# A change to a kernel

A Trainium2 kernel in raw Bass. Each change is traced through the code before it is run; then its result is given, and at the end why.

## The inputs

From the reference program:

~~~python
D_MODEL = 1024
BATCH = 1
SEQ = 512
DEPTH = 1
S5_GROUP = 16
S5_WIDTH = D_MODEL // 2
S5_GROUPS = S5_WIDTH // S5_GROUP
S5_STATE = 64
S5_DT_MIN = 0.001
S5_DT_MAX = 0.1
GLA_HEADS = 4
GLA_VAL_WIDTH = D_MODEL // 2
GLA_DV = GLA_VAL_WIDTH // GLA_HEADS
GLA_DK = GLA_DV // 2
GLA_KEY_WIDTH = GLA_HEADS * GLA_DK
GLA_GATE_RANK = 16
GLA_TAU = 16.0
GLA_CHUNK = 64
D_FF = ((8 * D_MODEL // 3 + 255) // 256) * 256
EPS = 1e-6
IN_SIZES = (S5_WIDTH, GLA_KEY_WIDTH, GLA_KEY_WIDTH, GLA_VAL_WIDTH, GLA_VAL_WIDTH,
            GLA_GATE_RANK, D_MODEL, D_MODEL)
IN_COLS = sum(IN_SIZES)
_first_inputs = first_inputs
_narrow_inputs = first_inputs
LRU_WIDTH = D_MODEL * 5 // 4
LRU_HEADS = 10
LRU_HEAD_DIM = LRU_WIDTH // LRU_HEADS
LRU_C = 8.0
LRU_CONV = 4
POOL_WIDTH = D_MODEL
POOL_WINDOWS = (2, 4, 8, 16)
POOL_GROUPS = len(POOL_WINDOWS)
POOL_GROUP_DIM = POOL_WIDTH // POOL_GROUPS
N_BRANCHES = 2
IN_WIDTH = LRU_WIDTH + POOL_WIDTH + N_BRANCHES * D_MODEL
FFN_CONV = 3
def setup_inputs(seed=0):
    out = dict(first_inputs(seed))
    for name, value in second_inputs(seed + 1).items():
        if name != "x":
            out[name + "_2"] = value
    return out
def setup_inputs(seed=0):
    import zlib
    import numpy as np
    out = dict(_drawn_inputs(seed))
    spreads = {}
    factors = {'s5_glu_b': 3.228,
     'g_mix_2': 8.0,
     'w_in_2': 8.0,
     'b_gate_2': 64.0,
     'conv_a_w_2': 64.0,
     'conv_a_b_2': 64.0,
     'wa_f_2': 64.0,
     'ba_f_2': 64.0,
     'wx_f_2': 64.0,
     'bx_f_2': 64.0,
     'lam_f_2': 64.0,
     'wa_b_2': 64.0,
     'ba_b_2': 64.0,
     'wx_b_2': 64.0,
     'bx_b_2': 64.0,
     'lam_b_2': 64.0,
     'w_pool_2': 8.0,
     'b_pool_2': 64.0,
     'pool_scale_2': 8.0,
     'p_a_2': 64.0,
     'p_b_2': 8.0,
     'w_out_2': 8.0,
     'g_ffn_2': 8.0,
     'w_up_2': 8.0,
     'conv_f_w_2': 8.0,
     'conv_f_b_2': 64.0,
     'w_down_2': 8.0}
    for name, (base, spread) in spreads.items():
        noise = np.random.default_rng([zlib.crc32(name.encode()), seed]).standard_normal(out[name].shape)
        drawn = base * np.exp(spread * noise) if base else spread * noise
        out[name] = __import__('jax').numpy.asarray(drawn.astype(out[name].dtype))
    for name, factor in factors.items():
        out[name] = (out[name] * factor).astype(out[name].dtype)
    return out
~~~

## The kernel

This version passes the check below. Parts that the changes do not touch are left out, as marked.

~~~python
import numpy as np
import concourse.bass as bass
from concourse import mybir
from contextlib import ExitStack
F32 = mybir.dt.float32
F32R = mybir.dt.float32r
U32 = mybir.dt.uint32
ALU = mybir.AluOpType
ACT = mybir.ActivationFunctionType
P = 128
S = 512
D = 1024
KD = D // P
FF = 2816
EPS = 1e-6
HALVES = (12, 10)
assert sum(HALVES) * P == FF
UNIT = 2048
# ... lines 19 to 32 left out
PAIRS = S // P
M1 = {"s5": 0, "k": 2, "q": 3, "v": 4, "r": 6, "gs": 8, "gg": 12, "pgla": 16, "glu": 20,
      "ps5": 22, "wout": 26}
M1_UNITS = 30
# ... lines 37 to 42 stand in the diff
EDGE = max(WINDOWS) // 2
M2 = {"ua": (0, 1, 2, 3, 4), "ub": (5, 6, 7, 8), "gb": (9, 10, 12, 13), "wp": (11,),
      "pb": (14, 15, 16, 17), "ga": (18, 19, 20, 21), "pa": tuple(range(22, 30)), "wout": (30, 31, 32, 33)}
M2_UNITS = 34
# ... lines 47 to 52 left out
    at = head_step(h)
    return M2["wp"][0] + 1 + at // KD, at % KD
def unit_begins(i):
    at = KD * (i - M2["wp"][0] - 1)
# ... lines 57 to 59 left out
class Tally:
    def __init__(self, sem):
        self.sem, self.base, self.local, self.turn, self.per = sem, 0, 0, None, 0
    def step(self, by=1):
        self.local += by
        return self.value()
# ... lines 66 to 70 left out
    before = [t.base + t.local for t in tallies]
# ... lines 72 to 83 left out
    before = [t.base + t.local for t in tallies]
# ... lines 85 to 96 left out
    at, out = 0, {}
    for name, width in names_widths:
# ... lines 99 to 101 left out
VECS, N_VECS = columns([("ffn1_norm", 8), ("mix_norm", 8), ("ffn2_norm", 8), ("final_norm", 8),
# ... lines 103 to 110 left out
def build(nc, A, out):
    ctx = ExitStack()
    with ctx:
        def sem(name):
            return ctx.enter_context(nc.semaphore(name))
        top = [16512]
        def put(name, shape, dt=F32, at=None):
            size = 4 * int(np.prod(shape[1:]))
            if at is None:
                at, top[0] = top[0], top[0] + -(-size // 32) * 32
            t = nc.alloc_sbuf_tensor_at(name, shape, dt, offset=at)
            return t
        vec = put("vec", [P, N_VECS])
# ... lines 124 to 136 left out
        whi = [put(f"whi{i}", [P, UNIT], F32R) for i in range(2)]
        wlo = [put(f"wlo{i}", [P, UNIT], F32R) for i in range(2)]
# ... lines 139 to 142 left out
        uhi = put("uhi", [P, KD, S], F32R)
        ulo = put("ulo", [P, KD, S], F32R)
        region = top[0]
        x = put("x", [P, KD, S])
        hhi = put("hhi", [P, max(HALVES), S], F32R)
        hlo = put("hlo", [P, max(HALVES), S], F32R)
        sil = put("sil", [P, 2, S])
        ht = put("ht", [P, 2, S])
        cva = put("cva", [P, 2, S])
        cvb = put("cvb", [P, 2, S])
        inv_first = put("inv_first", [P, S], at=region + 110 * 1024)
        top[0] = region + 112 * 1024
        assert top[0] <= 229344
        def at_kb(kb):
            return region + int(kb * 1024)
        acc_2 = put("acc_2", [P, S], at=at_kb(80))
# ... lines 159 to 164 stand in the diff
        turn_s = put("turn_s", [P, S], at=at_kb(96))
        turn_c = put("turn_c", [P, S], at=at_kb(98))
        turn_q = put("turn_q", [P, S], at=at_kb(100))
# ... lines 168 to 229 left out
        bank = [ctx.enter_context(nc.psum_tensor(f"bank{i}", [P, S], F32)) for i in range(4)]
        xb_all = ctx.enter_context(nc.psum_tensor("xb", [P, 4, S], F32))
        DB = [bank[0:2], bank[2:4]]
# ... lines 233 to 238 stand in the diff
        piece_lo = sem("piece_lo")
        first_hi = sem("first_hi")
        first_sq = sem("first_sq")
# ... lines 242 to 244 left out
        w_hi = sem("w_hi")
        w_lo = sem("w_lo")
        pe_done = sem("pe_done")
        evac = [sem("evac0"), sem("evac1")]
# ... lines 249 to 252 left out
        h_ready = sem("h_ready")
        acc_ready = sem("acc_ready")
# ... lines 255 to 258 left out
        spread = sem("spread")
        u_ready = sem("u_ready")
# ... lines 261 to 352 left out
        widths = ffn_widths + 16 * [UNIT] + 10 * [4 * 2 * P] + 4 * [UNIT] + ffn_widths \
# ... lines 354 to 356 left out
        def _(sp):
            def load(nb, it, src, width):
                if not (isinstance(it, int) and nb + 2 * it < 2):
                    sp.wait_ge(w_lo, nb - 1 + 2 * it)
                sp.dma_start(raw[nb % 2][:, 0:width], src).then_inc(raw_landed[nb % 2], 16)
# ... lines 362 to 382 left out
            def drive_from_dram():
                sp.wait_ge(trig_out, 16 * 8)
                sp.dma_start(drive_all[:, STEP5 - 1, :, :], A["b_rows"]).then_inc(drive_in, 16)
# ... lines 386 to 391 left out
            def read_from_dram():
                sp.wait_ge(drive_out, 16 * 4)
                sp.dma_start(c_in[:, :, :, :], A["c_states"]).then_inc(read_in, 16)
                sp.dma_start(b_in[:, :, :, :], A["b_states"]).then_inc(read_in, 16)
# ... lines 396 to 402 left out
            def low_from_dram():
                sp.wait_ge(read_ready, 1)
                sp.dma_start(low_raw[:, :], A["win1_alow"]).then_inc(low_in, 16)
# ... lines 406 to 424 left out
            def mixer1(nb):
# ... lines 426 to 435 left out
                for i in range(M1_UNITS):
                    load(nb + i, 0, src[i], src[i].shape[-1])
                    if i == 2:
                        sp.wait_ge(pe_done, nb)
# ... lines 440 to 453 left out
            def mixer2(nb):
                sent = 0
                for i in range(M2_UNITS):
                    name, u = M2_KIND[i]
                    src = A[name + "2"][u]
# ... lines 459 to 463 left out
                    while sent < HEADS and head_slot(sent)[0] <= i - 1:
# ... lines 465 to 468 left out
                        sp.dma_start(wg[sent % 2][:, :, :], A["wg2"][sent]).then_inc(wg_in[sent % 2], 16)
                        sent += 1
                    if i == M2["wout"][1]:
                        sp.wait_ge(pe_done, nb + M2["pa"][-1] + 1)
# ... lines 473 to 479 stand in the diff
                    sp.dma_start(raw[0][:, cols], src[:, cols]).then_inc(piece_in[q], 16)
                    sp.dma_start(x[:, 2 * q + 1, :], A["xT"][(2 * q + 1) * P:(2 * q + 2) * P, :])\
                        .then_inc(x_in[2 * q + 1], 16)
            def late_loads():
                sp.dma_start(vec[:, KD:], A["vec"][:, KD:]).then_inc(vec_in, 16)
                sp.dma_start(aup[:, :], A["aup"]).then_inc(aup_in, 16)
                sp.dma_start(lam_row[:, :, :], A["lam_rows"]).then_inc(row_in, 16)
            ffn1(A["up1"], (A["down1a"], A["down1b"]))
            mixer1(FFN_UNITS)
            nb = FFN_UNITS + M1_UNITS
            ffn(nb, A["up2"], (A["down2a"], A["down2b"]))
            mixer2(nb + FFN_UNITS)
            nb += FFN_UNITS + M2_UNITS
            ffn(nb, A["up3"], (A["down3a"], A["down3b"]))
            for t in range(2):
                tok = slice(t * S // 2, (t + 1) * S // 2)
# ... lines 496 to 501 left out
        def _(pool):
            steps = Tally(pool_step)
            def then(ins):
                ins.then_inc(pool_step, 1)
                pool.wait_ge(pool_step, steps.step())
            norms = Tally(rt_ready)
            def inverse_root(width=4, at=0):
                pool.wait_ge(rt_ready, norms.step())
                pool.tensor_tensor(out=nstat[:, at:at + width], in0=nstat[:, at:at + width],
                                   in1=nstat[:, 8:8 + width], op=ALU.pow).then_inc(rs_ready, 1)
# ... lines 512 to 548 left out
        def _(act):
            def high(nb, it, width):
                s = nb % 2
                act.wait_ge(raw_landed[s], 16 * (nb // 2 + s) + 16 * it)
                if not (isinstance(it, int) and nb + 2 * it < 2):
                    act.wait_ge(pe_done, nb - 1 + 2 * it)
                act.activation(whi[s][:, 0:width], raw[s][:, 0:width], ACT.Copy).then_inc(w_hi, 1)
            steps = Tally(act_step)
            def then(ins):
                ins.then_inc(act_step, 1)
                act.wait_ge(act_step, steps.step())
            def small5():
# ... lines 561 to 563 left out
                act.activation(v5[:, 0, :], vec[:, VECS["log_dt"]:VECS["log_dt"] + T5], ACT.Exp).then_inc(s5_exp, 1)
# ... lines 565 to 585 left out
            def keep_taps():
                act.wait_ge(taps_done, 1)
                act.activation(taps[:, :, :], XB[2], ACT.Copy).then_inc(taps_kept_in, 1)
            def mixer1(nb):
                widths = 16 * [UNIT] + 10 * [4 * 2 * P] + 4 * [UNIT]
# ... lines 591 to 613 left out
                def keep_o(p):
# ... lines 615 to 618 left out
                    act.activation(ut[:, 1, :], XB[3][:, :], ACT.Square).then_inc(o_kept, 1)
# ... lines 620 to 641 left out
                def glu(u):
                    i = M1["glu"] + u
                    act.wait_ge(pe_done, nb + i + 1)
# ... lines 645 to 669 left out
            def mixer2(nb):
# ... lines 671 to 678 left out
                def lru_functions(h):
# ... lines 680 to 694 left out
                    for n, func, dst, ready in ((1, ACT.Exp, lru_a, lru_exp), (0, ACT.Tanh, lru_v, lru_th)):
# ... lines 696 to 699 left out
                        last.then_inc(ready, 1)
# ... lines 701 to 725 left out
            def gate_tile(nb, func):
                s = nb % 2
                act.wait_ge(gate_in, n_gates.step())
                act.activation(sil[:, s, :], cva[:, s, :], func).then_inc(act_tile, 1)
            n_halves = Tally(conv_half)
            def middle_taps(nb, turns, m):
                s = nb % 2
                for half, dst in ((0, cva), (1, cvb)):
                    if half:
                        act.wait_ge(evac[s], nb // 2 + turns)
                    else:
                        act.wait_ge(conv_half, n_halves.step())
# ... lines 738 to 741 left out
            def ffn(nb, func, taps=False):
                for h, tiles in enumerate(HALVES):
                    def up_turn(it):
                        alone = isinstance(it, int)
# ... lines 746 to 751 left out
                    def down_turn(it):
                        for j in range(2):
                            late = taps and j and isinstance(it, int) and it == 0
                            if not late:
                                high(nb + j, it, tiles * P)
                            if isinstance(it, int) and it == 0:
# ... lines 758 to 767 left out
            def ffn1(func):
                jobs = {(0, 3): small5, (0, 5): lambda: turn_sines(0), (0, 7): lambda: turn_sines(1),
                        (0, 9): lambda: turn_sines(2), (0, 11): lambda: turn_sines(3),
                        (0, 12): row_dt, (0, 16): row_angles, (1, 12): keep_taps}
                nb = 0
                for h, tiles in enumerate(HALVES):
# ... lines 774 to 784 stand in the diff
                            gate_tile(nb + i, func)
                        if (h, i) in jobs:
# ... lines 787 to 792 stand in the diff
                act.wait_ge(gain_kept, 1)
                for k in range(KD):
                    act.wait_ge(x_in[k], 16)
                    act.activation(uhi[:, k, :], x[:, k, :], ACT.Identity, scale=first_gain[:, k:k + 1])\
                        .then_inc(first_hi, 1)
                    if k % 2 == 0:
                        q = k // 2
                        cols = slice(q * S, (q + 1) * S)
# ... lines 801 to 808 stand in the diff
            nb = FFN_UNITS + M1_UNITS
            ffn(nb, ACT.Silu)
            mixer2(nb + FFN_UNITS)
            nb += FFN_UNITS + M2_UNITS
            ffn(nb, ACT.Gelu_apprx_tanh, taps=True)
        @block.tensor
        def _(pe):
            def product(dst, w, cols, hi, lo, first, last):
                wh, wl = w[0][:, cols], w[1][:, cols]
# ... lines 818 to 827 stand in the diff
                    for job in between.get(k, ()):
# ... lines 829 to 836 stand in the diff
                                       hi[:, k, :], lo[:, k, :], k == 0, k == K - 1)
                last.then_inc(pe_done, 1)
            nacc = Tally(acc_ready)
            n_root = Tally(rs_ready)
            def sum_squares(accs=(acc,)):
                pe.wait_ge(acc_ready, nacc.step())
                for n, a in enumerate(accs):
                    for c in range(4):
                        last = pe.matmul(XB[0][:, 4 * n + c:4 * n + c + 1], a[:, c * P:(c + 1) * P],
                                         ones[:, 0:1], start=True, stop=True)
                last.then_inc(sums_out, 1)
            def root_columns(to, at, width=4):
                for c in range(width):
                    last = pe.matmul(XB[to][:, c * P:(c + 1) * P],
# ... lines 851 to 853 left out
            def spread_roots():
                pe.wait_ge(rs_ready, n_root.step())
                root_columns(1, 0).then_inc(spread, 1)
            def spread_two():
                pe.wait_ge(rs_ready, n_root.step())
                pe.wait_ge(roots_made, 1)
# ... lines 860 to 866 stand in the diff
            hs = [0]
            def build_taps():
                pe.wait_ge(read_ready, STEP5 + 1)
                for j in range(T5):
                    m, rows = j // 4, slice(F5 * (j % 4), F5 * (j % 4 + 1))
                    for part in range(2):
                        last = pe.matmul(XB[2][rows, m * P:(m + 1) * P], b_in[:, part, j, :],
                                         read_all[:, 0:STEP5, part, j, :], start=part == 0, stop=part == 1)
                last.then_inc(taps_done, 1)
            def last_pair(nb, tiles):
                for t in range(2):
                    tok = slice(t * S // 2, (t + 1) * S // 2)
                    for j in range(2):
                        s = (nb + j) % 2
                        if t == 0:
                            pe.wait_ge(w_lo, nb + j + 1)
                            pe.wait_ge(evac[s], (nb + j) // 2)
                        for k in range(tiles):
# ... lines 885 to 890 left out
                            last = product(DB[s][t][:, 0:S // 2], (whi[s], wlo[s]), slice(k * P, (k + 1) * P),
                                           hhi[:, k, tok], hlo[:, k, tok], k == 0, k == tiles - 1)
# ... lines 893 to 896 left out
            def half_sums(t, src, ready, tally):
                pe.wait_ge(ready, tally.step())
                for c in range(2 * t, 2 * t + 2):
                    at = c if src is acc else 4 + c
                    last = pe.matmul(XB[2 * t][:, at:at + 1], src[:, c * P:(c + 1) * P], ones[:, 0:1],
                                     start=True, stop=True)
                last.then_inc(sums_out, 1)
            def half_spread(t):
                pe.wait_ge(rs_ready, n_root.step())
                for c in range(2 * t, 2 * t + 2):
                    last = pe.matmul(XB[2 * t + 1][:, c * P:(c + 1) * P],
                                     nstat[:, c:c + 1].broadcast_to([P, P]), ident[:, :], start=True, stop=True)
                last.then_inc(spread, 1)
            def ffn(nb, rooted=rooted, between_down={}, ends=False):
                for h, tiles in enumerate(HALVES):
# ... lines 912 to 926 stand in the diff
                        rolled(pe, KD // 2 - 1, down_turn, [])
                        last_pair(nb + KD - 2, tiles)
                    else:
                        rolled(pe, KD // 2, down_turn, [])
                    nb += KD
                    hs[0] += tiles
                us[0] += KD
            def mixer1(nb):
                def a_up():
                    pe.wait_ge(aup_in, 16)
                    pe.wait_ge(alow_ready, 1)
                    for m in range(2):
                        last = pe.matmul(XB[m][:, :], aup[:, m * P:(m + 1) * P], alow[:, :], start=True, stop=True)
                    last.then_inc(aup_out, 1)
                def a_low():
                    pe.wait_ge(low_ready, 1)
                    for r in range(2):
                        for j in range(4):
                            at = 4 * r + j
                            last = pe.matmul(XB[3][F5 * j:F5 * (j + 1), :], low_w[:, at * F5:(at + 1) * F5],
                                             x[:, at, :], start=r == 0, stop=r == 1)
                    last.then_inc(alow_out, 1)
                def v_unit(i, side):
                    s = (nb + i) % 2
                    pe.wait_ge(w_lo, nb + i + 1)
                    pe.wait_ge(evac[s], (nb + i) // 2)
                    for t in range(PAIRS):
                        dst = DB[s][t // 2][:, (t % 2) * 2 * P:(t % 2 + 1) * 2 * P]
                        tok = slice(t * P, (t + 1) * P)
                        for k in range(KD):
# ... lines 957 to 959 left out
                            cols = slice(k * 2 * P, (k + 1) * 2 * P)
# ... lines 961 to 963 left out
                    last.then_inc(pe_done, 1)
# ... lines 965 to 1021 left out
                def o_spread(p):
                    pe.wait_ge(rs_ready, n_root.step())
                    root_columns(1, 0).then_inc(spread, 1)
                def drive(m):
                    pe.wait_ge(tab_in[m], 80)
                    s = (nb + M1["s5"] + m // 2) % 2
                    pe.wait_ge(evac[s], (nb + M1["s5"] + m // 2) // 2 + 1)
# ... lines 1029 to 1059 left out
                between = {i: {} for i in range(M1_UNITS)}
                between[0][5] = [sum_squares]
                between[1] = {0: [a_low, spread_roots], 4: [a_up]}
                for m, i in enumerate(DRIVE5):
                    between[i][1] = [lambda m=m: drive(m)]
                    between[i + 1][3] = [lambda m=m: read_out(m)]
                between[PAIR_FIRST][0] = [turn_kend]
                for p in range(PAIRS):
                    for k, job in gla_slots:
                        between[PAIR_FIRST + p + k // KD].setdefault(k % KD, []).append(lambda job=job, p=p: job(p))
                for i in range(M1_UNITS):
                    if M1["v"] <= i < M1["v"] + 2:
                        v_unit(i, between[i])
                    elif i < M1["pgla"]:
                        unit(nb + i, 0, KD, 2, uhi, ulo, u_tile if i == 0 else None, between[i])
                    elif i < M1["glu"]:
                        unit(nb + i, 0, 4, 2, yg_hi, yg_lo, None, between[i])
                    elif i < M1["ps5"]:
                        unit(nb + i, 0, 4, 2, z_hi, z_lo, (lambda k: pe.wait_ge(z_ready, k + 1)))
                    elif i < M1["wout"]:
                        unit(nb + i, 0, 4, 2, ys_hi, ys_lo, (lambda k: pe.wait_ge(ys_ready, k + 1)))
                    else:
# ... lines 1082 to 1087 stand in the diff
                    q = h % 2
                    pe.wait_ge(wg_in[q], 16 * (h // 2 + 1))
                    pe.wait_ge(xa_ready, HEADS)
                    if h:
# ... lines 1092 to 1094 left out
                    for n in range(4):
                        last = pe.matmul(XB[n][:, :], wg[q][:, n, :], xa[:, h, :],
                                         start=True, stop=True)
                    last.then_inc(lru_out, 1)
                def pool_unit(i):
                    s = (nb + i) % 2
                    pe.wait_ge(w_lo, nb + i + 1)
                    pe.wait_ge(evac[s], (nb + i) // 2)
                    for g in range(4):
# ... lines 1104 to 1111 left out
                        last.then_inc(wp_out if g < 3 else pe_done, 1)
                between = {i: {} for i in range(M2_UNITS)}
# ... lines 1114 to 1118 left out
                for i in range(M2_UNITS):
# ... lines 1120 to 1125 left out
                    elif name == "pb":
                        unit(nb + i, 0, KD, 2, t_hi, t_lo, lambda k: pe.wait_ge(t_ready, k + 1), side)
                    elif name == "pa":
                        unit(nb + i, 0, HEADS, 1, ya_hi, ya_lo, lambda k: pe.wait_ge(ya_ready, k + 1))
                    else:
                        unit(nb + i, 0, KD, 2, mix_hi_2, mix_lo_2, lambda k: pe.wait_ge(mixed, KD + k + 1))
# ... lines 1132 to 1140 left out
        def _(dve):
            steps = Tally(dve_step)
            def then(ins):
                ins.then_inc(dve_step, 1)
                dve.wait_ge(dve_step, steps.step())
# ... lines 1146 to 1151 left out
            def low(n, it=0, width=None):
                s = n % 2
                width = width or widths[n]
                dve.wait_ge(w_hi, n + 1 + 2 * it)
                dve.tensor_tensor(out=wlo[s][:, 0:width], in0=raw[s][:, 0:width],
                                  in1=whi[s][:, 0:width].bitcast(F32), op=ALU.subtract).then_inc(w_lo, 1)
            n_norm = Tally(sums_out)
            n_spread = Tally(spread)
            def means(sums, over):
                dve.wait_ge(sums_out, n_norm.step())
                dve.tensor_scalar(nstat[:, 0:4], sums, 1.0 / over, EPS, ALU.mult, ALU.add).then_inc(rt_ready, 1)
            def root():
                dve.engine_nop().then_inc(acc_ready, 1)
                means(XB[0][:, 0:4], D)
                dve.wait_ge(spread, n_spread.step())
            def prepare(gain, m):
                g = gain(m)
                then(dve.tensor_scalar(uhi[:, m, :], x[:, m, :], g, None, ALU.mult))
                dve.scalar_tensor_tensor(out=ulo[:, m, :], in0=x[:, m, :], scalar=g, in1=uhi[:, m, :].bitcast(F32),
                                         op0=ALU.mult, op1=ALU.subtract).then_inc(u_ready, 1)
            def gain_of(name):
                return lambda m: vec[:, bass.ds(VECS[name] + m, 1)]
            def keep_inverse(inv):
                then(dve.tensor_copy(inv[:, :], XB[1][:, :]))
            def norm_x(gain, ready, bank):
                for k in range(KD):
                    dve.scalar_tensor_tensor(out=x[:, k, :], in0=x[:, k, :], scalar=col(gain, k),
                                             in1=bank[:, :], op0=ALU.mult, op1=ALU.mult).then_inc(ready, 1)
            gates = Tally(act_tile)
            taps_made = Tally(tapped)
            n_h = Tally(h_ready)
            def split_h(src, m):
                then(dve.tensor_copy(hhi[:, m, :], src))
                dve.tensor_tensor(out=hlo[:, m, :], in0=src, in1=hhi[:, m, :].bitcast(F32),
                                  op=ALU.subtract).then_inc(h_ready, 1)
            def up_tile(nb, it, m, inv, width):
                s = nb % 2
                dve.wait_ge(pe_done, nb + 1 + 2 * it)
                dve.tensor_tensor(out=cva[:, s, :], in0=DB[s][0][:, :], in1=inv[:, :], op=ALU.mult)\
                   .then_inc(gate_in, 1)
# ... lines 1192 to 1198 stand in the diff
                js = slice(4 * g, 4 * g + 4)
                steps_b = steps4[:, :].unsqueeze(1).broadcast_to([P, 4, C5])
                hi, lo = (v5[:, n, js].unsqueeze(2).broadcast_to([P, 4, C5]) for n in (12, 13))
                a, b = (ut[:, n, :].rearrange("p (j c) -> p j c", j=4) for n in range(2))
                then(dve.tensor_tensor(out=a, in0=steps_b, in1=hi, op=ALU.mult))
# ... lines 1204 to 1206 left out
                then(dve.tensor_tensor(out=b, in0=steps_b, in1=lo, op=ALU.mult))
                dve.tensor_tensor(out=a, in0=a, in1=b, op=ALU.add).then_inc(turned, 1)
            def trig(g):
                dve.wait_ge(sines, g + 1)
                js = slice(4 * g, 4 * g + 4)
# ... lines 1212 to 1272 left out
            def conv_tile(nb, it, m, inv, width):
                s = nb % 2
                dve.wait_ge(pe_done, nb + 1 + 2 * it)
                dve.tensor_tensor(out=conv_src[:, 0, :], in0=DB[s][0][:, :], in1=inv[:, :], op=ALU.mult)\
                   .then_inc(conv_half, 1)
                dve.tensor_tensor(out=conv_src[:, 1, :], in0=DB[s][1][:, :], in1=inv[:, :], op=ALU.mult)\
                   .then_inc(evac[s], 1)
                dve.wait_ge(evac[s], nb // 2 + 1 + it)
                if width:
                    low(nb + 2, it, width)
                for half, dst in ((0, cva), (1, cvb)):
                    src = conv_src[:, half, :]
                    tap = [vec[:, bass.ds(VECS["conv_f_w_2"] + 44 * k + 22 * half + m, 1)] for k in range(3)]
                    dve.wait_ge(tapped, taps_made.step())
# ... lines 1287 to 1294 left out
                dve.wait_ge(act_tile, gates.step())
                then(dve.tensor_tensor(out=ht[:, s, :], in0=cvb[:, s, :], in1=sil[:, s, :], op=ALU.mult))
            def ffn(nb, tile, inv, share=0.5, then_gain=None, twice=False, ends=False):
                for h, tiles in enumerate(HALVES):
# ... lines 1299 to 1304 left out
                    def down_turn(it, after=(tiles * P, tiles * P)):
                        for j in range(2):
                            s, m = (nb + j) % 2, 2 * it + j
                            dve.wait_ge(pe_done, nb + j + 1 + 2 * it)
                            dve.scalar_tensor_tensor(out=x[:, m, :], in0=DB[s][0][:, :], scalar=share,
                                                     in1=x[:, m, :], op0=ALU.mult, op1=ALU.add).then_inc(evac[s], 1)
                            dve.wait_ge(evac[s], (nb + j) // 2 + 1 + it)
# ... lines 1312 to 1339 left out
            def last_pair(nb):
                tt, ts, stt = dve.tensor_tensor, dve.tensor_scalar, dve.scalar_tensor_tensor
                def add_in(t, j):
# ... lines 1343 to 1348 left out
                    else:
                        then(square)
                        tt(out=acc[:, tok], in0=acc[:, tok], in1=sq[:, tok], op=ALU.add).then_inc(acc_ready, 1)
                def part_means(t):
                    dve.wait_ge(sums_out, n_norm.step())
                    ts(nstat[:, 4 + 2 * t:6 + 2 * t], XB[2 * t][:, 2 * t:2 * t + 2], 1.0 / D, EPS, ALU.mult, ALU.add)
                def half_root(t):
                    dve.wait_ge(sums_out, n_norm.step())
# ... lines 1357 to 1368 left out
                dve.wait_ge(spread, n_spread.step())
# ... lines 1370 to 1374 left out
                dve.wait_ge(spread, n_spread.step())
                scaled(1, range(KD))
            def gained_low():
                dve.wait_ge(low_in, 16)
                gain = vec[:, VECS["mix_norm"]:VECS["mix_norm"] + KD].unsqueeze(2).broadcast_to([P, KD, F5])
# ... lines 1380 to 1382 left out
            def ffn1():
# ... lines 1384 to 1389 left out
                jobs[1, 0] = lambda: drive_power(0)
                for k in range(STEP5 + 1):
                    jobs[1, 4 + k] = lambda k=k: read_power(k)
                jobs[1, 17] = gained_low
# ... lines 1394 to 1400 stand in the diff
                    nb += tiles
                    if h == 1:
                        then(dve.memset(acc[:, :], 0.0))
                    for m in range(KD):
                        s = (nb + m) % 2
                        dve.wait_ge(pe_done, nb + m + 1)
                        dve.scalar_tensor_tensor(out=x[:, m, :], in0=DB[s][0][:, :], scalar=0.5, in1=x[:, m, :],
                                                 op0=ALU.mult, op1=ALU.add).then_inc(evac[s], 1)
                        dve.wait_ge(evac[s], (nb + m) // 2 + 1)
                        if h == 1:
                            prepare(gain_of("mix_norm"), m)
                        low(nb + m + 2)
# ... lines 1413 to 1417 left out
            LRE, LIM, DT = (vec[:, VECS[n]:VECS[n] + T5] for n in ("lam_re", "lam_im", "log_dt"))
            def small5():
# ... lines 1420 to 1429 left out
                dve.engine_nop().then_inc(s5_angle, 1)
# ... lines 1431 to 1480 left out
            def mixer2(nb):
# ... lines 1482 to 1484 left out
                def done(i):
                    dve.wait_ge(pe_done, nb + i + 1)
                def freed(i, ins):
                    s = (nb + i) % 2
                    ins.then_inc(evac[s], 1)
                    dve.wait_ge(evac[s], (nb + i) // 2 + 1)
                    low(nb + i + 2)
                def split(hi, lo, src, ready):
                    then(dve.tensor_copy(hi, src))
                    tt(out=lo, in0=src, in1=hi.bitcast(F32), op=ALU.subtract).then_inc(ready, 1)
# ... lines 1495 to 1555 left out
                def gate_inputs(name, u):
# ... lines 1557 to 1561 left out
                    dve.engine_nop().then_inc(gate2_in, 1)
# ... lines 1563 to 1615 left out
                def two_roots():
                    dve.engine_nop().then_inc(acc_ready, 1)
                    dve.wait_ge(sums_out, n_norm.step())
# ... lines 1619 to 1625 left out
                    dve.wait_ge(spread, n_spread.step())
# ... lines 1627 to 1629 left out
                dve.wait_ge(spread, n_spread.step())
# ... lines 1631 to 1663 left out
            def mixer1(nb):
# ... lines 1665 to 1667 left out
                def done(i):
                    dve.wait_ge(pe_done, nb + i + 1)
                def freed(i, ins):
                    s = (nb + i) % 2
                    ins.then_inc(evac[s], 1)
                    dve.wait_ge(evac[s], (nb + i) // 2 + 1)
# ... lines 1674 to 1704 left out
                def gate_r(u):
# ... lines 1706 to 1709 left out
                    dve.engine_nop().then_inc(r_in, 1)
                def gates(u):
# ... lines 1712 to 1717 left out
                    dve.engine_nop().then_inc(gates_in, 1)
# ... lines 1719 to 1742 left out
                def pair_out(p):
                    dve.wait_ge(spread, n_spread.step())
# ... lines 1745 to 1796 left out
                def glu(u):
# ... lines 1798 to 1807 left out
                    dve.engine_nop().then_inc(evac[(nb + i) % 2], 1)
                    low(nb + i + 2)
                def merge(u):
# ... lines 1811 to 1814 left out
                    ins.then_inc(evac[(nb + i) % 2], 1)
                    dve.wait_ge(evac[(nb + i) % 2], (nb + i) // 2 + 1)
# ... lines 1817 to 1840 left out
                tt(out=alow[:, :], in0=XB[3], in1=inv_first[:, :], op=ALU.mult).then_inc(alow_ready, 1)
# ... lines 1842 to 1845 left out
                for m in range(2):
                    ts(la[:, m, :], XB[m], col("gla_a_up_b", m), 0.0, ALU.add, ALU.min).then_inc(z_neg, 1)
# ... lines 1848 to 1903 left out
                for u in range(4):
                    merge(u)
                then(dve.memset(acc[:, :], 0.0))
# ... lines 1907 to 1912 stand in the diff
                dve.wait_ge(first_hi, k + 1)
                dve.scalar_tensor_tensor(out=ulo[:, k, :], in0=x[:, k, :], scalar=vec[:, VECS["ffn1_norm"] + k:
                                                                                      VECS["ffn1_norm"] + k + 1],
                                         in1=uhi[:, k, :].bitcast(F32), op0=ALU.mult, op1=ALU.subtract)\
                    .then_inc(u_ready, 1)
                if k % 2 == 0:
                    q = k // 2
                    cols = slice(q * S, (q + 1) * S)
                    dve.wait_ge(*((piece_hi, q + 1) if q < 3 else (w_hi, 1)))
# ... lines 1922 to 1934 stand in the diff
            mixer1(FFN_UNITS)
            nb = FFN_UNITS + M1_UNITS
            root()
            keep_inverse(inv_late)
            tt = dve.tensor_tensor
            final, g2 = (vec[:, VECS[n]:VECS[n] + KD] for n in ("final_norm", "g_mix_2"))
            tt(out=gains[:, 0, :], in0=final, in1=final, op=ALU.mult)
            then(tt(out=gains[:, 1, :], in0=final, in1=g2, op=ALU.mult))
            ffn(nb, up_tile, inv_late, then_gain=lambda m: gains[:, 1, bass.ds(m, 1)], twice=True)
            mixer2(nb + FFN_UNITS)
            nb += FFN_UNITS + M2_UNITS
            root()
# ... lines 1947 to 1966 left out
def lay_out(inp):
# ... lines 1968 to 1991 left out
    at = np.cumsum([0, 512, 256, 256, 512, 512, 16, D, D])
    s5, q, k, v_, r, low, gs, gg = (w[:, at[i]:at[i + 1]] for i in range(8))
# ... lines 1994 to 2029 left out
~~~

## The check

Each version is built for the chip and then run in the instruction-level simulator with its race detector on. The run must end, and the outputs must be finite and agree with the reference within bounds. A version can fail by a data race, a semaphore race, a deadlock, NaN or inf, wrong values, a read of memory that it has not written, or a refusal by the build. The simulator fills memory that was never written with NaN and refuses most reads of bytes that still belong to an earlier tile.

## Change 1, to the kernel above

~~~diff
--- before.py
+++ after.py
@@ -37,6 +37,8 @@
 DRIVE5 = (2, 4, 6, 8)
 PAIR_FIRST = 10
 F5 = P // 4
+STILL = 10
+FIRST_SUMS, FIRST_SPREAD = 5, KD + 1
 HEADS = 10
 LRU_C = 8.0
 WINDOWS = (2, 4, 8, 16)
@@ -159,6 +161,7 @@
         gains = put("gains", [P, 2, KD], at=at_kb(82))
         conv_src = put("conv_src", [P, 2, S], at=at_kb(84))
         first_squares = put("first_squares", [P, KD, S], at=at_kb(64))
+        zeros = put("zeros", [P, P], at=at_kb(62))
         first_gain = put("first_gain", [P, KD], at=at_kb(80))
         cos_all = put("cos_all", [P, T5, C5], at=at_kb(80))
         sin_all = put("sin_all", [P, T5, C5], at=at_kb(88))
@@ -233,6 +236,7 @@
         XB = [xb_all[:, i, :] for i in range(4)]
         vec_in = sem("vec_in")
         vec_first = sem("vec_first")
+        still = sem("still")
         gain_kept = sem("gain_kept")
         piece_in = [sem(f"piece_in{q}") for q in range(4)]
         piece_hi = sem("piece_hi")
@@ -473,7 +477,6 @@
                         for k in range(KD):
                             sp.dma_start(x[:, k, :], x_kept[k]).then_inc(x_back, 16)
             def first_loads(src):
-                sp.dma_start(vec[:, 0:KD], A["vec"][:, 0:KD]).then_inc(vec_first, 16)
                 for q in range(4):
                     cols = slice(q * S, (q + 1) * S)
                     sp.dma_start(x[:, 2 * q, :], A["xT"][2 * q * P:(2 * q + 1) * P, :]).then_inc(x_in[2 * q], 16)
@@ -774,11 +777,11 @@
                     for i in range(tiles + KD):
                         if nb + i == 0:
                             first_high()
-                            first_square(0)
+                            first_square(0, 2)
                         else:
                             high(nb + i, 0, UNIT if i < tiles else tiles * P)
                         if nb + i == 1:
-                            first_square(KD // 2)
+                            first_square(2, KD)
                             act.wait_ge(vec_in, 16)
                             act.wait_ge(const_made, 1)
                         if 2 <= i < tiles + 2:
@@ -787,6 +790,7 @@
                             jobs[h, i]()
                     nb += tiles + KD
             def first_high():
+                act.dma_start(vec[:, 0:KD], A["vec"][:, 0:KD]).then_inc(vec_first, 16)
                 act.wait_ge(vec_first, 16)
                 act.activation(first_gain[:, :], vec[:, VECS["ffn1_norm"]:VECS["ffn1_norm"] + KD], ACT.Copy)\
                     .then_inc(gain_kept, 1)
@@ -801,8 +805,8 @@
                         act.wait_ge(piece_in[q], 16)
                         act.activation(whi[0][:, cols], raw[0][:, cols], ACT.Copy)\
                             .then_inc(piece_hi if q < 3 else w_hi, 1)
-            def first_square(k0):
-                for k in range(k0, k0 + KD // 2):
+            def first_square(k0, k1):
+                for k in range(k0, k1):
                     act.activation(first_squares[:, k, :], x[:, k, :], ACT.Square).then_inc(first_sq, 1)
             ffn1(ACT.Silu)
             mixer1(FFN_UNITS)
@@ -818,10 +822,30 @@
                 pe.matmul(dst, wh, hi, start=first, stop=False)
                 pe.matmul(dst, wh, lo, start=False, stop=False)
                 return pe.matmul(dst, wl, hi, start=False, stop=last)
-            def unit(nb, it, K, M, hi, lo, ready=None, between={}, pieces=False):
+            def first_unit():
+                w = whi[0], wlo[0]
+                for k in range(KD):
+                    q = k // 2
+                    if k % 2 == 0:
+                        pe.wait_ge(*((piece_hi, q + 1) if q < 3 else (w_hi, 1)))
+                    pe.wait_ge(first_hi, k + 1)
+                    cols = [slice((2 * k + m) * P, (2 * k + m + 1) * P) for m in range(2)]
+                    for m in range(2):
+                        pe.matmul(DB[0][m][:, :], w[0][:, cols[m]], uhi[:, k, :], start=k == 0, stop=False)
+                    if k % 2:
+                        for m in range(2):
+                            pe.matmul(DB[0][m][:, :], w[1][:, cols[m]], uhi[:, k, :], start=False, stop=False)
+                    pe.wait_ge(u_ready, k + 1)
+                    for m in range(2):
+                        last = pe.matmul(DB[0][m][:, :], w[0][:, cols[m]], ulo[:, k, :], start=False, stop=k == KD - 1)
+                    if k % 2 == 0:
+                        pe.wait_ge(*((piece_lo, q + 1) if q < 3 else (w_lo, 1)))
+                        for m in range(2):
+                            pe.matmul(DB[0][m][:, :], w[1][:, cols[m]], uhi[:, k, :], start=False, stop=False)
+                last.then_inc(pe_done, 1)
+            def unit_high_first(nb, it, K, M, hi, lo, ready=None, between={}):
                 s = nb % 2
-                if not pieces:
-                    pe.wait_ge(w_lo, nb + 1 + 2 * it)
+                pe.wait_ge(w_hi, nb + 1 + 2 * it)
                 if not (isinstance(it, int) and nb + 2 * it < 2):
                     pe.wait_ge(evac[s], nb // 2 + it)
                 for k in range(K):
@@ -829,8 +853,28 @@
                         job()
                     if ready:
                         ready(k)
-                    if pieces and k % 2 == 0:
-                        pe.wait_ge(*((piece_lo, k // 2 + 1) if k < KD - 2 else (w_lo, 1)))
+                    for m in range(M):
+                        w = whi[s][:, (k * M + m) * P:(k * M + m + 1) * P]
+                        pe.matmul(DB[s][m][:, :], w, hi[:, k, :], start=k == 0, stop=False)
+                        pe.matmul(DB[s][m][:, :], w, lo[:, k, :], start=False, stop=False)
+                pe.wait_ge(w_lo, nb + 1 + 2 * it)
+                for k in range(K):
+                    for job in between.get(K + k, ()):
+                        job()
+                    for m in range(M):
+                        w = wlo[s][:, (k * M + m) * P:(k * M + m + 1) * P]
+                        last = pe.matmul(DB[s][m][:, :], w, hi[:, k, :], start=False, stop=k == K - 1)
+                last.then_inc(pe_done, 1)
+            def unit(nb, it, K, M, hi, lo, ready=None, between={}):
+                s = nb % 2
+                pe.wait_ge(w_lo, nb + 1 + 2 * it)
+                if not (isinstance(it, int) and nb + 2 * it < 2):
+                    pe.wait_ge(evac[s], nb // 2 + it)
+                for k in range(K):
+                    for job in between.get(k, ()):
+                        job()
+                    if ready:
+                        ready(k)
                     for m in range(M):
                         at = (k * M + m) * P
                         last = product(DB[s][m][:, :], (whi[s], wlo[s]), slice(at, at + P),
@@ -860,7 +904,7 @@
                 root_columns(1, 4).then_inc(spread, 1)
                 root_columns(2, 0).then_inc(spread, 1)
             rooted = {7: [sum_squares]}, {3: [spread_roots]}
-            rooted_first = {}, {2: [sum_squares], 5: [spread_roots]}
+            rooted_first = {}, {FIRST_SUMS: [sum_squares], FIRST_SPREAD: [spread_roots]}
             us = [0]
             def u_tile(k):
                 pe.wait_ge(u_ready, us[0] + k + 1)
@@ -912,15 +956,22 @@
                     def up_turn(it):
                         alone = isinstance(it, int)
                         for j in range(2):
+                            if alone and nb == 0:
+                                if j == 0:
+                                    first_unit()
+                                else:
+                                    unit_high_first(nb + j, it, KD, 2, uhi, ulo, None, rooted[j])
+                                continue
                             unit(nb + j, it, KD, 2, uhi, ulo,
                                  u_tile if alone and j == 0 and h == 0 else None,
-                                 rooted[j] if alone and h == 0 else {}, alone and nb + j == 0)
+                                 rooted[j] if alone and h == 0 else {})
                     def down_turn(it):
                         alone = isinstance(it, int)
                         for j in range(2):
-                            unit(nb + j, it, tiles, 1, hhi, hlo,
-                                 (lambda k: pe.wait_ge(h_ready, hs[0] + k + 1)) if alone and j == 0 else None,
-                                 between_down if alone and j == 1 and h == 1 else {})
+                            (unit_high_first if alone and j else unit)(
+                                nb + j, it, tiles, 1, hhi, hlo,
+                                (lambda k: pe.wait_ge(h_ready, hs[0] + k + 1)) if alone and j == 0 else None,
+                                between_down if alone and j == 1 and h == 1 else {})
                     rolled(pe, tiles // 2, up_turn, [])
                     nb += tiles
                     if ends and h == 1:
@@ -1082,6 +1133,9 @@
                         unit(nb + i, 0, KD, 2, mix_hi_1, mix_lo_1, lambda k: pe.wait_ge(mixed, k + 1))
                     if i == 0:
                         us[0] += KD
+            pe.wait_ge(still, 1)
+            for _ in range(STILL):
+                pe.matmul(XB[0][:, 0:P], zeros[:, :], zeros[:, :], start=True, stop=True)
             pe.wait_ge(const_made, 1)
             def mixer2(nb):
                 def head_gates(h):
@@ -1192,7 +1246,8 @@
                 dve.tensor_tensor(out=cvb[:, s, :], in0=DB[s][1][:, :], in1=inv[:, :], op=ALU.mult)\
                    .then_inc(evac[s], 1)
                 dve.wait_ge(evac[s], nb // 2 + 1 + it)
-                low(nb + 2, it, width)
+                if width:
+                    low(nb + 2, it, width)
                 dve.wait_ge(act_tile, gates.step())
                 then(dve.tensor_tensor(out=ht[:, s, :], in0=cvb[:, s, :], in1=sil[:, s, :], op=ALU.mult))
             def turn(g):
@@ -1394,7 +1449,7 @@
                 nb = 0
                 for h, tiles in enumerate(HALVES):
                     for i in range(tiles):
-                        up_tile(nb + i, 0, i, inv_first, widths[nb + i + 2])
+                        up_tile(nb + i, 0, i, inv_first, widths[nb + i + 2] if nb + i else 0)
                         split_h(ht[:, (nb + i) % 2, :], i)
                         if (h, i) in jobs:
                             jobs[h, i]()
@@ -1907,6 +1962,7 @@
                 dve.wait_ge(x_back, 16 * KD)
                 for u in range(4):
                     residual(M1["wout"] + u, 2 * u)
+            dve.memset(zeros[:, :], 0.0).then_inc(still, 1)
             then(dve.memset(acc[:, :], 0.0))
             dve.wait_ge(vec_first, 16)
             for k in range(KD):
@@ -1922,13 +1978,15 @@
                     dve.tensor_tensor(out=wlo[0][:, cols], in0=raw[0][:, cols], in1=whi[0][:, cols].bitcast(F32),
                                       op=ALU.subtract).then_inc(piece_lo if q < 3 else w_lo, 1)
             for k in range(KD):
-                if k == KD // 2:
-                    low(1)
                 dve.wait_ge(first_sq, k + 1)
                 then(dve.tensor_tensor(out=acc[:, :], in0=acc[:, :], in1=first_squares[:, k, :], op=ALU.add))
+            dve.engine_nop().then_inc(acc_ready, 1)
+            low(1)
             dve.wait_ge(vec_in, 16)
             dve.wait_ge(const_made, 1)
-            root()
+            means(XB[0][:, 0:4], D)
+            low(2)
+            dve.wait_ge(spread, n_spread.step())
             keep_inverse(inv_first)
             ffn1()
             dve.engine_nop().then_inc(x_done, KD)
~~~

### Trace

1. The hunks in order.
- Constants: `STILL = 10`, `FIRST_SUMS, FIRST_SPREAD = 5, KD + 1` = 5, 9.
- SBUF: `zeros` [128,128] F32, 512 bytes, at region + 62 KiB.
- Semaphore `still`.
- SP: the load of `vec[:, 0:KD]` is removed; ACT issues it at the head of `first_high`.
- ACT: `first_square` covers k 0..1 before `high(1)` and 2..7 after it.
- PE: new `first_unit` and `unit_high_first`; `unit` loses `pieces`; `rooted_first` keys become 5 and 9. In `ffn`, unit 0 goes to `first_unit`, unit 1 to `unit_high_first`, and so does the second down unit of each peeled turn. Ten matmuls of zeros go into `XB[0][:, 0:P]` at the start.
- DVE: `up_tile` skips `low` when width is 0; ffn1 passes 0 for unit 0; a memset of zeros is added; `low(1)` moves after the sum of squares; `root()` is opened out with `low(2)` inside.

2. Does `zeros` share bytes with live data? `x` takes 0..16 KiB of the region (8·512·4), `hhi` 16..40, `hlo` 40..64, `sil` from 64. So `zeros` lies in `hlo[:, 11, :]`. The first printed writer there is `split_h` for tile 11, behind `dve.wait_ge(pe_done, nb + 1 + 2 * it)` with value 12. The ten matmuls precede unit 0 on PE, and the Trainium skill's TensorE page says matmuls complete in program order, so pe_done of 12 puts their reads in the past. `first_squares` begins at 64 KiB and does not touch 62..62.5. The tensors of lines 168 to 229 are left out; no early printed writer reaches 62 KiB.

3. Who writes `zeros` before PE reads it? `dve.memset(zeros[:, :], 0.0).then_inc(still, 1)`, and PE has `pe.wait_ge(still, 1)`. The memset waits on nothing in the printed lines around it. Both operands are F32 in SBUF, the output is 128 fp32 columns of one bank, `start=True`. `sum_squares` later overwrites columns 0..3 of that bank with `start=True`, on the same engine, and DVE reads them only after `sums_out`. No bank meeting follows.

4. Is the moved `vec` load ordered? ACT issues it, then waits `vec_first` 16 before `first_gain`; DVE also waits 16. One DMA increments the semaphore, so 16 is full completion. `late_loads` writes `vec[:, KD:]`, disjoint columns. An ACT-issued DMA is HWDGE and legal.

5. `first_unit`, operands by hand. For k the columns are blocks 2k and 2k+1. Piece q covers columns 512q..512q+511, blocks 4q..4q+3, that is k = 2q and 2q+1.
- k=0: waits piece_hi 1 and first_hi 1; hi·hi for two m with start; skips the odd branch; waits u_ready 1, hi·lo; waits piece_lo 1, lo·hi.
- k=1: first_hi 2; hi·hi; lo·hi (piece_lo 1 already seen); u_ready 2; hi·lo.
- k=6: waits w_hi 1, later w_lo 1, the names ACT and DVE use for q=3.
- k=7: hi·hi, lo·hi, hi·lo with `stop=True`; no even branch follows.
All three products appear once per k and m. `last` is the final PE instruction, so pe_done covers every read. The two m groups are in separate banks, so the first_mm clears do not meet.

6. Can unit 0 lock with its producers? DVE for each k waits first_hi k+1, writes ulo, increments u_ready, and for even k waits the hi piece and writes the lo piece. ACT writes uhi k, then the piece for even k. Neither waits on PE in this phase. No cycle.

7. `unit_high_first` for unit 1: waits w_hi ≥ 2 (ACT `high(1)`, which waits raw_landed[1] ≥ 16 and, since 1 < 2, no pe_done). No evac wait as 1 < 2. `ready` is None: are uhi and ulo whole? Unit 0 waited first_hi 8 and u_ready 8 earlier on the same queue. First pass k=0 starts banks DB[1][0..1]; k=5 runs `sum_squares`, waiting acc_ready 1. Then w_lo ≥ 2, second pass; k=1 has key 8+1 = 9, `spread_roots`. Stop is at k=7 for each m. Each key is met once.

8. DVE and PE interlock there. DVE adds eight squares, each with `then`; the nop raises acc_ready to 1 after the last completed. `low(1)` needs w_hi 2 and makes w_lo 2. Then vec_in and const_made, and `means` waits sums_out 1, from PE at k=5, which needed only w_hi 2 and acc_ready 1. Pool answers rt_ready with rs_ready; PE at key 9 waits rs_ready with w_lo 2 already met.

Is `low(2)` before the spread wait a trap? It waits w_hi ≥ 3; ACT `high(2)` waits raw_landed[0] ≥ 16 and pe_done ≥ 1. SP `load(2)` waits w_lo ≥ 1, met by the pieces. pe_done 1 is unit 0 and needs none of the norm. ACT reaches `high(2)` after squares 2..7, vec_in and const_made; `gate_tile(2)`, the gate of unit 0, comes after it in the same trip. So w_hi 3 arrives and DVE goes on to spread 1. The position of `late_loads` in the SP order is left out; a load of unit 3 before it would need w_lo 2, which DVE gives before waiting vec_in.

9. Does `low(2)` overwrite wlo[0] early? w_hi 3 follows ACT's wait of pe_done 1, so unit 0 has read wlo[0]. PE unit 1 reads wlo[1]. Then w_lo 3 lets SP load unit 4 into raw[0], whose readers high(2) and low(2) are both done.

10. The count of `low` calls: pieces give unit 0, then `low(1)`, `low(2)`, and `up_tile` for unit 0 passes width 0, so nothing is doubled; unit 1 calls `low(3)`, which waits w_hi 4, ACT waiting pe_done 2. The last up tile of h=0, unit 11, calls `low(13)`. The sequence is unbroken. In the other ffns the widths passed to `tile` are left out (lines 1299 to 1304), so a falsy width there cannot be excluded; `conv_tile` in the same role already has the same test.

11. `first_squares` overlaps `sil`, `ht`, `cva`, `cvb` (64..80 KiB). The later ACT squares 2..7 all come before DVE's completed adds, and cva is first written in `up_tile(0)`, later on DVE; `sil` is written by ACT after gate_in. Closed.

12. Down turns: the second unit, j=1, M=1, K=12 or 10. It waits w_hi nb+2 and evac[s], reads hhi/hlo that the j=0 unit's `h_ready` waits covered, then w_lo. Jobs of `between_down` with keys below K run in the first pass, after the wait for w_hi in place of the one for w_lo, which implied it, so no new dependency. whi[s] is rewritten only after pe_done of this unit, raised by its last matmul. w_hi has one increment per unit in the printed code, so nb+1 is exact.

13. Could `alone` hold for a later trip and call `first_unit` twice? The body of `rolled` is left out. The jobs `rooted[j] if alone and h == 0` carry the same condition; a second integer trip would run `sum_squares` again against a single acc_ready step, so one integer trip is what the printed counts support.

14. Weighing. No fault follows from the printed lines. The riskiest new access is `low(2)` writing wlo[0] before the first up tile; `act.wait_ge(pe_done, nb - 1 + 2 * it)` inside `high(2)` closes it, through DVE's wait on w_hi 3. Next is `zeros` in hlo, closed by DVE's pe_done wait. Residual doubt is in omitted lines: the widths in `ffn` and other early users of 62 KiB. The forecast is that the version will pass.

Verdict before the run: it passes the check (chance of passing: 90 in 100).

### Result

The version passed the check. It also gave the right result on a Trainium2 chip.

## Why change 1 passed

A near version failed with a data race:

~~~text
RaceCondition: Single-core race (core 0)
WRITE(first_squares_83) without proper synchronization with prior op READ(cva_77) which is PE instruction #10, but this WRITE is only synchronized with PE instructions through #0.
Prior Instruction I-2060 :  PE Matmult out=[dt.float32@xb_set:[[2048, 128], [1, 128]]] in=[dt.float32@cva_77_set:[[1024, 128], [1, 128]], dt.float32@cva_77_set:[[1024, 128], [1, 128]]] start_tensor_calc=True stop_tensor_calc=True tile_size=(128, 128) tile_position=(0, 0) 
[cut]
~~~

From that version to this one:

~~~diff
--- before.py
+++ after.py
@@ -162,4 +162,5 @@
         conv_src = put("conv_src", [P, 2, S], at=at_kb(84))
         first_squares = put("first_squares", [P, KD, S], at=at_kb(64))
+        zeros = put("zeros", [P, P], at=at_kb(62))
         first_gain = put("first_gain", [P, KD], at=at_kb(80))
         cos_all = put("cos_all", [P, T5, C5], at=at_kb(80))
@@ -1135,5 +1136,5 @@
             pe.wait_ge(still, 1)
             for _ in range(STILL):
-                pe.matmul(XB[0][:, 0:P], cva[:, 0, 0:P], cva[:, 0, 0:P], start=True, stop=True)
+                pe.matmul(XB[0][:, 0:P], zeros[:, :], zeros[:, :], start=True, stop=True)
             pe.wait_ge(const_made, 1)
             def mixer2(nb):
@@ -1962,5 +1963,5 @@
                 for u in range(4):
                     residual(M1["wout"] + u, 2 * u)
-            dve.memset(cva[:, 0, 0:P], 0.0).then_inc(still, 1)
+            dve.memset(zeros[:, :], 0.0).then_inc(still, 1)
             then(dve.memset(acc[:, :], 0.0))
             dve.wait_ge(vec_first, 16)
~~~

The ten `STILL` matmuls read `zeros` while ACT and DVE are already preparing unit 0, so the place where it could most easily break is where those 512 bytes lie. They are at 62 KiB, inside `hlo[:, 11, :]` (62 to 64 KiB), below `first_squares` (64 to 80 KiB). The next printed writer there is `split_h` for tile 11, after `dve.wait_ge(pe_done, nb + 1 + 2 * it)` with value 12. The warm-up matmuls precede unit 0 on PE, and the Trainium skill's TensorE page says matmuls complete in program order, so that wait covers them. The producer side is `.then_inc(still, 1)` and `pe.wait_ge(still, 1)`.

The near version used `cva[:, 0, 0:P]` instead. That tile begins at 72 KiB, the bytes of `first_squares[:, 4, :]`. ACT writes that square after `high(1)`, whose `pe_done` wait is skipped because 1 < 2, so nothing printed orders it after the PE reads. The message names `WRITE(first_squares_83)` against `READ(cva_77)` by a PE Matmult with both operands from cva; likely it is one of the `STILL` matmuls and square 4, since the writer's index is cut. The rule, from the message, is that a write must be synchronized with prior reads of the same bytes by another engine; the code's address sum shows the overlap.

The trace in hindsight. Step 2 decided it: it placed `zeros` in `hlo[:, 11, :]`, below `first_squares`, and closed the reuse with pe_done 12. Step 11 listed the overlap of `first_squares` with `cva` that the near version fell into. Step 14 put `low(2)` first among the risks; the near version's failure lay in its second, the home of `zeros`. Steps 2, 8, 10 and 13 left doubts on left-out lines: other early users of 62 KiB, the place of `late_loads`, the widths in `ffn`, and the body of `rolled`. The pass shows that none of them fails this check; the separate chip run gave the right result.

To carry over. When a warm-up operand is placed in borrowed SBUF bytes, list every tensor aliased onto those bytes and find, for each later writer on another engine, the wait that puts it after the warm-up reads.
